# A change to a kernel

A Trainium2 kernel in Tile for eight cores. Each change is traced through the code before it is run; then its result is given, and at the end why.

## The inputs

From the reference program:

~~~python
D_MODEL = 2048
BATCH = 1
SEQ = 512
DEPTH = 1
N_META = 16
GRID_W = 64
Q_BLOCK = 128
HEAD_DIM = 128
MIX_WIDTH = D_MODEL
A_WIDTH = MIX_WIDTH // 2
A_HEADS = A_WIDTH // HEAD_DIM
A_KV_HEADS = 2
A_GROUP = A_HEADS // A_KV_HEADS
B_WIDTH = MIX_WIDTH - A_WIDTH
B_V_DIM = HEAD_DIM
B_QK_DIM = HEAD_DIM // 2
B_HEADS = B_WIDTH // B_V_DIM
ROPE_THETA = 10000.0
NORM_EPS = 1e-6
A_Q_COLS = A_HEADS * HEAD_DIM
A_KV_COLS = A_KV_HEADS * HEAD_DIM
A_GATE_COLS = A_WIDTH
B_QK_COLS = B_HEADS * 2 * B_QK_DIM
B_V_COLS = B_HEADS * B_V_DIM
B_GATE_COLS = B_WIDTH
IN_PROJ_SIZES = (A_Q_COLS, A_KV_COLS, A_KV_COLS, A_GATE_COLS,
                 B_QK_COLS, B_QK_COLS, B_V_COLS, B_GATE_COLS)
IN_PROJ_WIDTH = sum(IN_PROJ_SIZES)
SPLIT_POINTS = tuple(int(c) for c in np.cumsum(IN_PROJ_SIZES)[:-1])
kernel_name = "hybrid_gqa_axial_diffattn_alibi_sandwich"
_drawn_inputs = setup_float32
def setup_float32(seed: int = 0) -> dict:
    key = jax.random.key(0)
    ks = jax.random.split(key, 13)
    f32 = jnp.float32
    return {
        "x": jax.random.normal(ks[0], (BATCH, SEQ, D_MODEL), f32),
        "meta_tokens": jax.random.normal(ks[1], (N_META, D_MODEL), f32),
        "pre_norm_g": 1.0 + 0.02 * jax.random.normal(ks[2], (DEPTH, D_MODEL), f32),
        "w_in": jax.random.normal(ks[3], (DEPTH, D_MODEL, IN_PROJ_WIDTH), f32) * D_MODEL ** -0.5,
        "q_norm_g": 1.0 + 0.02 * jax.random.normal(ks[4], (DEPTH, HEAD_DIM), f32),
        "k_norm_g": 1.0 + 0.02 * jax.random.normal(ks[5], (DEPTH, HEAD_DIM), f32),
        "lambda_q1": 0.1 * jax.random.normal(ks[6], (DEPTH, B_QK_DIM), f32),
        "lambda_k1": 0.1 * jax.random.normal(ks[7], (DEPTH, B_QK_DIM), f32),
        "lambda_q2": 0.1 * jax.random.normal(ks[8], (DEPTH, B_QK_DIM), f32),
        "lambda_k2": 0.1 * jax.random.normal(ks[9], (DEPTH, B_QK_DIM), f32),
        "subln_g": 1.0 + 0.02 * jax.random.normal(ks[10], (DEPTH, B_V_DIM), f32),
        "w_out": jax.random.normal(ks[11], (DEPTH, MIX_WIDTH, D_MODEL), f32) * MIX_WIDTH ** -0.5,
        "post_norm_g": 1.0 + 0.02 * jax.random.normal(ks[12], (DEPTH, D_MODEL), f32),
    }
def setup_float32(seed=0):
    import zlib
    import numpy as np
    out = dict(_drawn_inputs(seed))
    spreads = {}
    factors = {'q_norm_g': 25.986,
     'k_norm_g': 21.807,
     'lambda_q1': 3.014,
     'lambda_k2': 8.0,
     'subln_g': 9.347,
     'post_norm_g': 35.769}
    for name, (base, spread) in spreads.items():
        noise = np.random.default_rng([zlib.crc32(name.encode()), seed]).standard_normal(out[name].shape)
        drawn = base * np.exp(spread * noise) if base else spread * noise
        out[name] = __import__('jax').numpy.asarray(drawn.astype(out[name].dtype))
    for name, factor in factors.items():
        out[name] = (out[name] * factor).astype(out[name].dtype)
    return out
def setup_inputs():
    return {k: jnp.asarray(v).astype(jnp.bfloat16) for k, v in setup_float32(0).items()}
~~~

## The kernel

This version passes the check below.

~~~python
import math
import numpy as np
import concourse.bass as bass
import concourse.tile as tile
from concourse import mybir
from concourse.masks import make_identity
BF = mybir.dt.bfloat16
F32 = mybir.dt.float32
ACT = mybir.ActivationFunctionType
ALU = mybir.AluOpType
AX = mybir.AxisListType
G = [list(range(8))]
EPS = 1e-6
D = 2048
KT = 16
NB = 4
QA, KA, VA, GA, QB, KB, VB, GB = 0, 1024, 1280, 1536, 2560, 3584, 4608, 5632
def input_shard_spec():
    eight = ("core_a", "core_b", "hbm")
    return {"w_out": (None, None, eight), "post_norm_g": (None, eight), "meta_tokens": (eight, None)}
def rope_tables():
    inv = 10000.0 ** (-np.arange(0, 64, 2, dtype=np.float32) / 64.0)
    t = np.arange(512)
    row = (t // 64).astype(np.float32)[:, None] * inv[None]
    col = (t % 64).astype(np.float32)[:, None] * inv[None]
    ang = np.concatenate([row, col], 1)
    both = np.stack([np.cos(ang), np.sin(ang)], 0).astype(np.float32)
    return both.reshape(2, 4, 128, 64).transpose(2, 0, 1, 3).copy()
def kernel(tc, ins, outs):
    nc = tc.nc
    E = mybir.EngineType
    SYNC = mybir.DependencyInfo(mybir.DependencyClass.Sync, mybir.DependencyReason.DATA)
    def after(a, b):
        tc.add_manual_dep(a.ins, b.ins.name, SYNC, reason="order")
    x = ins["x"][0]
    w = ins["w_in"][0].rearrange("(t p) c -> p t c", p=128)
    w_out = ins["w_out"][0].rearrange("(t p) c -> p t c", p=128)
    out = outs[0][0]
    rope_d = nc.inline_tensor(rope_tables(), name="rope_tab")
    slope_d = nc.inline_tensor(
        (-(2.0 ** -(np.arange(8, dtype=np.float32) + 1.0))).reshape(8, 1).astype(np.float32), name="slope_tab"
    )
    with (
        tc.sbuf_pool(name="c", bufs=1) as cp,
        tc.sbuf_pool(name="wk", bufs=2) as wp,
        tc.tile_pool(name="tp", bufs=2, space=bass.MemoryType.PSUM) as tpp,
        tc.tile_pool(name="mm", bufs=3, space=bass.MemoryType.PSUM) as mmp,
        tc.tile_pool(name="sp", bufs=1, space=bass.MemoryType.PSUM) as spp,
    ):
        hs = [cp.tile([128, 4, 64], BF, name=f"hs{c}") for c in range(4)]
        hms = cp.tile([128, KT, 2], BF, name="hms")
        hmr = cp.tile([128, 8, KT, 2], BF, name="hmr")
        hc = [cp.tile([128, 4, 512], BF, name=f"hc{c}") for c in range(4)]
        kvm = cp.tile([128, 5, 64], BF, name="kvm")
        kvall = cp.tile([128, 8, 5, 64], BF, name="kvall")
        obs = [cp.tile([128, 2, 128], BF, name=f"obs{b}") for b in range(2)]
        obr = [cp.tile([128, 8, 2, 128], BF, name=f"obr{b}") for b in range(2)]
        oas = [cp.tile([128, 128], BF, name=f"oas{b}") for b in range(NB)]
        oar = [cp.tile([128, 8, 128], BF, name=f"oar{b}") for b in range(NB)]
        sss = [cp.tile([128, 1], F32, name=f"sss{b}") for b in range(NB)]
        ssr = [cp.tile([128, 8, 1], F32, name=f"ssr{b}") for b in range(NB)]
        fs = [cp.tile([128, 256], BF, name=f"fs{b}") for b in range(NB)]
        fr = [cp.tile([128, 8, 256], BF, name=f"fr{b}") for b in range(NB)]
        shared = hc + [hmr, kvall] + obr + oar + ssr + fr
        with (
            tc.manual_schedule(),
            tc.collective(replica_groups=G, shared_outs=[t[:] for t in shared], sems=len(shared) + 1) as cc,
        ):
            kernel_body(nc, tc, cc, ins, after, x, w, w_out, out, rope_d, slope_d, cp, wp, tpp, mmp, spp,
                        hs, hms, hc, hmr, kvm, kvall, obs, obr, oas, oar, sss, ssr, fs, fr)
def kernel_body(nc, tc, cc, ins, after, x, w, w_out, out, rope_d, slope_d, cp, wp, tpp, mmp, spp,
                hs, hms, hc, hmr, kvm, kvall, obs, obr, oas, oar, sss, ssr, fs, fr):
    sem_i = [0]
    local = cc.sems[-1]
    ninc = nc.gpsimd.remote_dma_broadcast_local_sem_inc
    def bcast(dst, src, pat):
        sem = cc.sems[sem_i[0]]
        sem_i[0] += 1
        inc = cc.remote_dma_broadcast_einops(dst, src, remote_sem=sem, repeat=pat)
        cc.wait_inc(sem, inc, acquire=[dst])
    nc.scalar.preload_act_table_set("natural_log_exp_and_others")
    xs = cp.tile([66, D], BF, name="xs")
    pid = nc.sync.partition_id()
    nc.sync.dma_start(out=xs[0:64, :], in_=x[bass.ds(pid * 64, 64), :])
    nc.scalar.dma_start(out=xs[64:66, :], in_=ins["meta_tokens"][:, :])
    g16 = cp.tile([128, 128], BF, name="g16")
    nc.vector.memset(g16[:], 0.0)
    nc.scalar.dma_start(out=g16[0:16, :], in_=ins["pre_norm_g"][0].rearrange("(t p) -> t p", p=128))
    dpid = nc.vector.partition_id()
    apid = nc.scalar.partition_id()
    wkv = cp.tile([128, KT, 192], BF, name="wkv")
    wq = {n: cp.tile([128, KT, 128], BF, name=f"w{n}") for n in ("kb", "qb", "qa", "gb", "ga")}
    wo = cp.tile([128, KT, 256], BF, name="wo")
    xcol = cp.tile([128, 4, 256], BF, name="xcol")
    kvoff = KA + (pid // 4) * 128 + ((pid // 2) % 2) * 256 + (pid % 2) * 64
    for h in range(2):
        k = slice(8 * h, 8 * h + 8)
        nc.sync.dma_start(out=wkv[:, k, 64:192], in_=w[:, k, bass.ds(VB + pid * 128, 128)])
        nc.sync.dma_start(out=wkv[:, k, 0:64], in_=w[:, k, bass.ds(kvoff, 64)])
    ident = cp.tile([128, 128], BF, name="ident")
    ones = cp.tile([128, 128], BF, name="ones")
    make_identity(nc, ident[:])
    gain = cp.tile([128, 2, 128], BF, name="gain")
    rope = cp.tile([128, 2, 4, 64], F32, name="rope")
    lamv = cp.tile([128, 4, 64], BF, name="lamv")
    subc = cp.tile([128, 1], BF, name="subc")
    slope = cp.tile([128, 1], F32, name="slope")
    pg = cp.tile([128, 256], BF, name="pg")
    mT = cp.tile([128, KT, 128], BF, name="mT")
    nc.gpsimd.memset(mT[:], 0.0)
    nc.gpsimd.memset(ones[:], 1.0)
    epsc = cp.tile([128, 1], F32, name="epsc")
    nc.vector.memset(epsc[:], EPS)
    def rsqrt(dst, src, n):
        t = wp.tile([src.shape[0], src.shape[1]], F32, name="rs_t")
        nc.scalar.activation(t[:], src, ACT.Ln, bias=epsc[0 : src.shape[0], 0:1], scale=1.0 / n)
        nc.scalar.activation(dst, t[:], ACT.Exp, scale=-0.5)
    gT = cp.tile([128, KT], BF, name="gT")
    pt = tpp.tile([128, 128], BF, name="pt")
    nc.tensor.transpose(pt[:], g16[:], ident[:])
    nc.vector.tensor_copy(gT[:], pt[:, 0:KT])
    ssx = cp.tile([66, 2], F32, name="ssx")
    rx = cp.tile([66, 2], F32, name="rx")
    xq = cp.tile([66, 2, 1024], BF, name="xq")
    nc.scalar.activation(xq[:, 0, :], xs[:, 0:1024], ACT.Square, accum_out=ssx[:, 0:1])
    nc.vector.tensor_tensor_reduce(out=xq[:, 1, :], in0=xs[:, 1024:2048], in1=xs[:, 1024:2048], scale=1.0 / D, scalar=EPS, op0=ALU.mult, op1=ALU.add, accum_out=ssx[:, 1:2])
    nc.scalar.activation(rx[:, 0:1], ssx[:, 0:1], ACT.Ln, bias=ssx[:, 1:2], scale=1.0 / D)
    nc.scalar.activation(rx[:, 1:2], rx[:, 0:1], ACT.Exp, scale=-0.5)
    dh = cp.tile([66, 66], BF, name="dh")
    dl = cp.tile([66, 66], BF, name="dl")
    nc.vector.tensor_scalar(out=dh[:], in0=ident[0:66, 0:66], scalar1=rx[:, 1:2], scalar2=None, op0=ALU.mult)
    nc.vector.scalar_tensor_tensor(out=dl[:], in0=ident[0:66, 0:66], scalar=rx[:, 1:2], in1=dh[:], op0=ALU.mult, op1=ALU.subtract)
    ev = None
    for c in range(4):
        pt = tpp.tile([128, 4, 66], F32, name="pt") if c < 2 else mmp.tile([128, 4, 66], F32, name="mm")
        for i in range(4):
            kt = 4 * c + i
            nc.tensor.matmul(pt[:, i, :], lhsT=xs[:, 128 * kt : 128 * kt + 128], rhs=dh[:], start=True, stop=False)
            nc.tensor.matmul(pt[:, i, :], lhsT=xs[:, 128 * kt : 128 * kt + 128], rhs=dl[:], start=False, stop=True)
        ev = nc.vector.tensor_tensor(out=hs[c][:], in0=pt[:, :, 0:64], in1=gT[:, 4 * c : 4 * c + 4].unsqueeze(2).broadcast_to([128, 4, 64]), op=ALU.mult)
        nc.vector.tensor_tensor(out=hms[:, 4 * c : 4 * c + 4, :], in0=pt[:, :, 64:66], in1=gT[:, 4 * c : 4 * c + 4].unsqueeze(2).broadcast_to([128, 4, 2]), op=ALU.mult)
        sem = cc.sems[sem_i[0]]
        sem_i[0] += 1
        inc = 0
        for i in range(4):
            inc += cc.remote_dma_broadcast_einops(hc[c][:, i, :].rearrange("p (r f) -> p r f", r=8), hs[c][:, i, :], remote_sem=sem, repeat="R p f -> S p R f", local_sem=local)
        cc.wait_inc(sem, inc, acquire=[hc[c][:]])
    bcast(hmr[:], hms[:], "R p k f -> S p R k f")
    ld = []
    def load(o, i):
        d = nc.sync.dma_start(out=o, in_=i)
        if len(ld) < 3:
            after(d, ev)
        else:
            after(d, ld[-3])
        ld.append(d)
    load(slope[:], slope_d[bass.ds(pid, 1), 0].partition_broadcast(128))
    load(rope[:], rope_d[:, :, :, :])
    for n, o in (("kb", KB), ("qb", QB), ("gb", GB), ("qa", QA), ("ga", GA)):
        for h in range(2):
            k = slice(8 * h, 8 * h + 8)
            load(wq[n][:, k, :], w[:, k, bass.ds(o + pid * 128, 128)])
        if n == "gb":
            nc.sync.dma_start(out=subc[:], in_=ins["subln_g"][0].rearrange("(p f) -> p f", f=1))
            nc.sync.dma_start(out=pg[:], in_=ins["post_norm_g"][0].partition_broadcast(128))
    for h in range(2):
        load(wo[:, 8 * h : 8 * h + 8, :], w_out[:, 8 * h : 8 * h + 8, :])
    load(xcol[:], x[:, bass.ds(pid * 256, 256)].rearrange("(j p) c -> p j c", p=128))
    nc.gpsimd.dma_start(out=gain[:, 0, :], in_=ins["q_norm_g"][0].partition_broadcast(128))
    nc.gpsimd.dma_start(out=gain[:, 1, :], in_=ins["k_norm_g"][0].partition_broadcast(128))
    for i, n in enumerate(("lambda_q1", "lambda_k1", "lambda_q2", "lambda_k2")):
        nc.gpsimd.dma_start(out=lamv[:, i, :], in_=ins[n][0].partition_broadcast(128))
    dist = cp.tile([128, 912], F32, name="dist")
    biasT = cp.tile([128, 912], F32, name="biasT")
    nc.gpsimd.iota(dist[:], pattern=[[-1, 912]], base=400, channel_multiplier=1, allow_small_or_imprecise_dtypes=True)
    qz = [cp.tile([128, 512], BF, name=f"qz{i}") for i in range(2)]
    nc.gpsimd.memset(qz[0][64:128, :], 0.0)
    nc.gpsimd.memset(qz[1][0:64, :], 0.0)
    nc.gpsimd.tensor_scalar(out=dist[:], in0=dist[:], scalar1=slope[:, 0:1], scalar2=0.0, op0=ALU.mult, op1=ALU.add)
    cg = cp.tile([128, 2, 4, 128], F32, name="cg")
    sg = cp.tile([128, 2, 4, 128], F32, name="sg")
    gq = cp.tile([128, 2, 128], F32, name="gq")
    gn = cp.tile([128, 2, 128], F32, name="gn")
    sc = (1.0 / math.sqrt(128.0), 1.0)
    for i in range(2):
        nc.gpsimd.tensor_scalar(out=gq[:, i, :], in0=gain[:, i, :], scalar1=sc[i], scalar2=0.0, op0=ALU.mult, op1=ALU.add)
        nc.gpsimd.tensor_scalar(out=gn[:, i, :], in0=gain[:, i, :], scalar1=-sc[i], scalar2=0.0, op0=ALU.mult, op1=ALU.add)
        for a in range(2):
            for b in range(2):
                o = slice(64 * a + 32 * b, 64 * a + 32 * b + 32)
                p = slice(64 * a + 32 * (1 - b), 64 * a + 32 * (1 - b) + 32)
                t = slice(32 * a, 32 * a + 32)
                nc.gpsimd.tensor_tensor(out=cg[:, i, :, o], in0=rope[:, 0, :, t], in1=gq[:, i, o].unsqueeze(1).broadcast_to([128, 4, 32]), op=ALU.mult)
                g_ = gn if b == 0 else gq
                nc.gpsimd.tensor_tensor(out=sg[:, i, :, o], in0=rope[:, 1, :, t], in1=g_[:, i, p].unsqueeze(1).broadcast_to([128, 4, 32]), op=ALU.mult)
    vB = cp.tile([128, 5, 128], BF, name="vB")
    kv = spp.tile([128, 3, 512], F32, name="s")
    kvo = [kv[:, j // 2, 192 * (j % 2) : 192 * (j % 2) + 192] for j in range(5)]
    for c in range(4):
        for j in range(4):
            for i in range(4):
                kt = 4 * c + i
                nc.tensor.matmul(kvo[j], lhsT=hc[c][:, i, 128 * j : 128 * j + 128], rhs=wkv[:, kt, :], start=kt == 0 and j % 2 == 0, stop=kt == KT - 1, skip_group_check=True)
    nc.vector.tensor_copy(mT[:, :, 0:16].rearrange("p k (r t) -> p r k t", r=8), hmr[:])
    for kt in range(KT):
        nc.tensor.matmul(kvo[4], lhsT=mT[:, kt, :], rhs=wkv[:, kt, :], start=kt == 0, stop=kt == KT - 1, skip_group_check=True)
    for j in range(5):
        nc.scalar.activation(kvm[:, j, :], kvo[j][:, 0:64], ACT.Copy)
    bcast(kvall[:], kvm[:], "R p j f -> S p R j f")
    cc.wait_inc(local, 16 * ninc, acquire_for_writing=[t[:] for t in hs], block_collective=True)
    for j in range(5):
        nc.vector.tensor_copy(vB[:, j, :], kvo[j][:, 64:192])
    kT = cp.tile([128, 528], BF, name="kT")
    def chpass(n, meta=False, ps=None, half=None):
        if ps is None:
            ps = mmp.tile([128, 512], F32, name="mm")
        pm = mmp.tile([128, 16], F32, name="mm") if meta else None
        for kt in range(KT) if half is None else range(8 * half, 8 * half + 8):
            nc.tensor.matmul(ps[:], lhsT=wq[n][:, kt, :], rhs=hc[kt // 4][:, kt % 4, :], start=kt == 0, stop=kt == KT - 1)
        if meta:
            for kt in range(KT):
                nc.tensor.matmul(pm[:], lhsT=wq[n][:, kt, :], rhs=mT[:, kt, 0:16], start=kt == 0, stop=kt == KT - 1)
        return ps, pm
    ps, pm = chpass("kb", True)
    nc.vector.tensor_copy(kT[:, 0:16], pm[:])
    nc.vector.tensor_copy(kT[:, 16:528], ps[:])
    nc.vector.scalar_tensor_tensor(out=biasT[:], in0=dist[:], scalar=-1.0, in1=dist[:], op0=ALU.mult, op1=ALU.min)
    dots = cp.tile([128, 2], F32, name="dots")
    lamj = cp.tile([128, 64], F32, name="lamj")
    for i in range(2):
        nc.vector.tensor_tensor_reduce(out=lamj[:], in0=lamv[:, 2 * i, :], in1=lamv[:, 2 * i + 1, :], scale=1.0, scalar=0.0, op0=ALU.mult, op1=ALU.add, accum_out=dots[:, i : i + 1])
    elam = cp.tile([128, 2], F32, name="elam")
    nc.scalar.activation(elam[:], dots[:], ACT.Exp)
    nlam = cp.tile([128, 1], F32, name="nlam")
    nc.vector.scalar_tensor_tensor(out=nlam[:], in0=elam[:, 1:2], scalar=-0.2, in1=elam[:, 0:1], op0=ALU.add, op1=ALU.subtract)
    subs = cp.tile([128, 1], F32, name="subs")
    ps, _ = chpass("qb")
    nc.vector.tensor_scalar(out=qz[0][0:64, :], in0=ps[0:64, :], scalar1=0.125, scalar2=None, op0=ALU.mult)
    nc.scalar.activation(qz[1][64:128, :], ps[64:128, :], ACT.Copy, scale=0.125)
    def rope_apply(dst, src, which):
        u = wp.tile([128, 4, 128], F32, name="ru")
        v = wp.tile([128, 4, 128], F32, name="rv")
        nc.gpsimd.tensor_tensor(out=u[:], in0=src, in1=cg[:, which], op=ALU.mult)
        s4 = src.rearrange("p j (a b c) -> p (j a) b c", a=2, b=2)
        v4 = v[:].rearrange("p j (a b c) -> p (j a) b c", a=2, b=2)
        g4 = sg[:, which].rearrange("p j (a b c) -> p (j a) b c", a=2, b=2)
        for i in range(2):
            nc.gpsimd.tensor_tensor(out=v4[:, :, i, :], in0=s4[:, :, 1 - i, :], in1=g4[:, :, i, :], op=ALU.mult)
        nc.gpsimd.tensor_tensor(out=dst, in0=u[:], in1=v[:], op=ALU.add)
    qaT = cp.tile([128, 512], BF, name="qaT")
    qss = cp.tile([128, 4], F32, name="qss")
    qrr = cp.tile([128, 4], F32, name="qrr")
    qn = cp.tile([128, 4, 128], F32, name="qn")
    qr = cp.tile([128, 4, 128], BF, name="qr")
    qst = {}
    def qa_pass(j):
        if j == 0:
            qst["ps"] = mmp.tile([128, 4, 128], F32, name="mm")
        ps = qst["ps"]
        for kt in range(KT):
            nc.tensor.matmul(ps[:, j, :], lhsT=hc[kt // 4][:, kt % 4, 128 * j : 128 * j + 128], rhs=wq["qa"][:, kt, :], start=kt == 0, stop=kt == KT - 1)
    def qa_norm():
        ps = qst["ps"]
        for j in range(4):
            qsq = wp.tile([128, 128], F32, name="qsq")
            nc.scalar.activation(qsq[:], ps[:, j, :], ACT.Square, accum_out=qss[:, j : j + 1])
        rsqrt(qrr[:], qss[:], 128.0)
        nc.vector.tensor_tensor(out=qn[:], in0=ps[:], in1=qrr[:].unsqueeze(2).broadcast_to([128, 4, 128]), op=ALU.mult)
        rope_apply(qr[:], qn[:], 0)
    def qa_xpose():
        pt = tpp.tile([128, 4, 128], BF, name="pt")
        for j in range(4):
            nc.tensor.transpose(pt[:, j, :], qr[:, j, :], ident[:])
        nc.vector.tensor_copy(qaT[:].rearrange("p (j t) -> p j t", j=4), pt[:])
    kaT = cp.tile([128, 528], BF, name="kaT")
    vA = cp.tile([128, 5, 128], BF, name="vA")
    kss = cp.tile([128, 5], F32, name="kss")
    krr = cp.tile([128, 5], F32, name="krr")
    kn = cp.tile([128, 5, 128], F32, name="kn")
    kr = cp.tile([128, 5, 128], BF, name="kr")
    def va_prep():
        g4 = (apid // 4) * 4
        for i in range(2):
            nc.scalar.activation(vA[:, :, 64 * i : 64 * i + 64], kvall[:, bass.ds(g4 + 2 + i, 1), :, :].rearrange("p o j f -> p (o j) f"), ACT.Copy)
    def ka_norm():
        g4 = (apid // 4) * 4
        for j in range(5):
            ksq = wp.tile([128, 2, 64], F32, name="ksq")
            nc.scalar.activation(ksq[:], kvall[:, bass.ds(g4, 2), j, :], ACT.Square, accum_out=kss[:, j : j + 1])
        rsqrt(krr[:], kss[:], 128.0)
    def ka_rope():
        d4 = (dpid // 4) * 4
        for i in range(2):
            nc.vector.tensor_tensor(
                out=kn[:, :, 64 * i : 64 * i + 64],
                in0=kvall[:, bass.ds(d4 + i, 1), :, :].rearrange("p o j f -> p (o j) f"),
                in1=krr[:].unsqueeze(2).broadcast_to([128, 5, 64]),
                op=ALU.mult,
            )
        rope_apply(kr[:, 0:4, :], kn[:, 0:4, :], 1)
        nc.gpsimd.tensor_tensor(out=kr[:, 4, :], in0=kn[:, 4, :], in1=gq[:, 1, :], op=ALU.mult)
    def ka_xpose():
        pt = tpp.tile([128, 5, 128], BF, name="pt")
        for j in range(5):
            nc.tensor.transpose(pt[:, j, :], kr[:, j, :], ident[:])
        nc.vector.tensor_copy(kaT[:, 16:528].rearrange("p (j t) -> p j t", j=4), pt[:, 0:4, :])
        nc.vector.tensor_copy(kaT[:, 0:16], pt[:, 4, 0:16])
    gate = {n: cp.tile([128, 512], BF, name=f"gate_{n}") for n in ("gb", "ga")}
    gtmp = [cp.tile([128, 512], F32, name=f"ge{i}") for i in range(2)]
    def gfin1(n):
        e = gtmp[n == "ga"]
        nc.scalar.activation(e[:], gp[n][:], ACT.Exp, scale=-1.0)
        nc.vector.tensor_scalar(out=e[:], in0=e[:], scalar1=1.0e30, scalar2=1.0, op0=ALU.min, op1=ALU.add)
        nc.scalar.activation(e[:], e[:], ACT.Ln)
        nc.scalar.activation(e[:], e[:], ACT.Exp, scale=-1.0)
    def gfin2(n, scale):
        e = gtmp[n == "ga"]
        if scale is not None:
            nc.vector.scalar_tensor_tensor(out=gate[n][:], in0=gp[n][:], scalar=scale, in1=e[:], op0=ALU.mult, op1=ALU.mult)
        else:
            nc.vector.tensor_tensor(out=gate[n][:], in0=gp[n][:], in1=e[:], op=ALU.mult)
    def xp(a):
        pt = tpp.tile([128, 5, 128], BF, name="pt")
        nc.tensor.transpose(pt[:, 4, :], a[:, 0:128], ident[:])
        for t in range(4):
            nc.tensor.transpose(pt[:, t, :], a[:, 16 + 128 * t : 144 + 128 * t], ident[:])
        aT = wp.tile([128, 5, 128], BF, name="aT")
        nc.vector.tensor_copy(aT[:], pt[:])
        return aT
    def pv(aT, v):
        po = mmp.tile([128, 128], F32, name="mm")
        for t in range(5):
            nc.tensor.matmul(po[:], lhsT=v[:, t, :], rhs=aT[:, t, :], start=t == 0, stop=t == 4)
        return po
    state = {}
    def sb(b):
        q = slice(128 * b, 128 * b + 128)
        s = spp.tile([128, 1536], F32, name="s")
        nc.tensor.matmul(s[:, 0:512], lhsT=qz[0][:, q], rhs=kT[:, 0:512], start=True, stop=True)
        nc.tensor.matmul(s[:, 512:528], lhsT=qz[0][:, q], rhs=kT[:, 512:528], start=True, stop=True)
        nc.tensor.matmul(s[:, 528:1024], lhsT=qz[1][:, q], rhs=kT[:, 0:496], start=True, stop=True, skip_group_check=True)
        nc.tensor.matmul(s[:, 1024:1056], lhsT=qz[1][:, q], rhs=kT[:, 496:528], start=True, stop=True)
        bias = biasT[:, 384 - 128 * b : 384 - 128 * b + 528]
        nm = wp.tile([128, 2], F32, name="nm")
        l = wp.tile([128, 2], F32, name="l")
        p = []
        for i in range(2):
            sbt = wp.tile([128, 528], F32, name=f"sb{i}")
            nc.vector.tensor_tensor_reduce(out=sbt[:], in0=s[:, 528 * i : 528 * i + 528], in1=bias, scale=-1.0, scalar=3.0e38, op0=ALU.add, op1=ALU.min, accum_out=nm[:, i : i + 1])
            pi = wp.tile([128, 528], BF, name=f"p{i}")
            nc.scalar.activation(pi[:], sbt[:], ACT.Exp, bias=nm[:, i : i + 1], scale=-1.0, accum_out=l[:, i : i + 1])
            p.append(pi)
        state["bp", b] = (p, l)
    def smb(b):
        p, l = state["bp", b]
        rl = wp.tile([128, 2], F32, name="rl")
        c2 = wp.tile([128, 1], F32, name="c2")
        nc.vector.reciprocal(rl[:], l[:])
        nc.vector.tensor_scalar(out=c2[:], in0=rl[:, 1:2], scalar1=nlam[:, 0:1], scalar2=None, op0=ALU.mult)
        nc.vector.tensor_scalar(out=p[0][:], in0=p[0][:], scalar1=rl[:, 0:1], scalar2=None, op0=ALU.mult)
        a = wp.tile([128, 528], BF, name="a")
        nc.vector.scalar_tensor_tensor(out=a[:], in0=p[1][:], scalar=c2[:, 0:1], in1=p[0][:], op0=ALU.mult, op1=ALU.add)
        state["b", b] = a
    o2s = [cp.tile([128, 128], BF, name=f"o2{b}") for b in range(NB)]
    oraw = [cp.tile([128, 128], F32, name=f"oraw{b}") for b in range(NB)]
    def tb(b):
        state["bt", b] = xp(state["b", b])
    def pb(b):
        q = slice(128 * b, 128 * b + 128)
        po = pv(state["bt", b], vB)
        nc.scalar.activation(o2s[b][:], po[:], ACT.Square)
        nc.vector.tensor_tensor(out=oraw[b][:], in0=po[:], in1=gate["gb"][:, q], op=ALU.mult)
    def nb(b):
        q = slice(128 * b, 128 * b + 128)
        pss = mmp.tile([128, 128], F32, name="mm")
        nc.tensor.matmul(pss[:], lhsT=ones[:], rhs=o2s[b][:], start=True, stop=True)
        ro = wp.tile([128, 128], F32, name="ro")
        rsqrt(ro[:], pss[:], 128.0)
        nc.gpsimd.tensor_tensor(out=obs[b // 2][:, b % 2, :], in0=oraw[b][:], in1=ro[:], op=ALU.mult)
    def sa(b):
        q = slice(128 * b, 128 * b + 128)
        if b % 2 == 0:
            state["s"] = spp.tile([128, 1536], F32, name="s")
        s = state["s"]
        if b % 2 == 0:
            nc.tensor.matmul(s[:, 0:512], lhsT=qaT[:, q], rhs=kaT[:, 0:512], start=True, stop=True)
            nc.tensor.matmul(s[:, 512:528], lhsT=qaT[:, q], rhs=kaT[:, 512:528], start=True, stop=True)
        else:
            nc.tensor.matmul(s[:, 528:1024], lhsT=qaT[:, q], rhs=kaT[:, 0:496], start=True, stop=True, skip_group_check=True)
            nc.tensor.matmul(s[:, 1024:1056], lhsT=qaT[:, q], rhs=kaT[:, 496:528], start=True, stop=True)
        sr = s[:, 528 * (b % 2) : 528 * (b % 2) + 528]
        nm = wp.tile([128, 1], F32, name="nma")
        l = wp.tile([128, 1], F32, name="la")
        nc.vector.tensor_reduce(out=nm[:], in_=sr, axis=AX.X, op=ALU.max, negate=True)
        p = wp.tile([128, 528], BF, name="pa")
        nc.scalar.activation(p[:], sr, ACT.Exp, bias=nm[:, 0:1], accum_out=l[:])
        state["ap", b] = (p, l)
    def sma(b):
        p, l = state["ap", b]
        rl = wp.tile([128, 1], F32, name="rla")
        nc.vector.reciprocal(rl[:], l[:])
        nc.vector.tensor_scalar(out=p[:], in0=p[:], scalar1=rl[:, 0:1], scalar2=None, op0=ALU.mult)
        state["a", b] = p
    def ta(b):
        state["at", b] = xp(state["a", b])
    def pa(b):
        q = slice(128 * b, 128 * b + 128)
        po = pv(state["at", b], vA)
        nc.vector.tensor_tensor(out=oas[b][:], in0=po[:], in1=gate["ga"][:, q], op=ALU.mult)
        bcast(oar[b][:], oas[b][:], "R p q -> S p R q")
    def op_b(b):
        if b % 2 == 0:
            state["y", b // 2] = mmp.tile([128, 2, 256], F32, name="mm")
        py = state["y", b // 2][:, b % 2, :]
        for r in range(8):
            nc.tensor.matmul(py, lhsT=obr[b // 2][:, r, b % 2, :], rhs=wo[:, 8 + r, :], start=r == 0 and b % 2 == 0, stop=False, skip_group_check=True)
    def op_a(b):
        py = state["y", b // 2][:, b % 2, :]
        for r in range(8):
            nc.tensor.matmul(py, lhsT=oar[b][:, r, :], rhs=wo[:, r, :], start=False, stop=r == 7, skip_group_check=True)
        ysq = wp.tile([128, 256], F32, name="ysq")
        nc.scalar.activation(ysq[:], py, ACT.Square, accum_out=sss[b][:])
        bcast(ssr[b][:], sss[b][:], "R p f -> S p R f")
        yp = wp.tile([128, 256], F32, name="yp")
        nc.vector.tensor_tensor(out=yp[:], in0=py, in1=pg[:], op=ALU.mult)
        state["yp", b] = yp
    def fin(b):
        yss = wp.tile([128, 1], F32, name="yss")
        yr = wp.tile([128, 1], F32, name="yr")
        nc.vector.tensor_reduce(out=yss[:], in_=ssr[b][:, :, 0], axis=AX.X, op=ALU.add)
        rsqrt(yr[:], yss[:], float(D))
        nc.vector.scalar_tensor_tensor(out=fs[b][:], in0=state["yp", b][:], scalar=yr[:, 0:1], in1=xcol[:, b, :], op0=ALU.mult, op1=ALU.add)
        bcast(fr[b][:], fs[b][:], "R p f -> S p R f")
        nc.sync.dma_start(out=out[128 * b : 128 * b + 128, :], in_=fr[b][:].rearrange("p r f -> p (r f)"))
    gp = {}
    def gpiece(n, i):
        if i == 0:
            gp[n] = mmp.tile([128, 512], F32, name="mm")
        for kt in range(4 * i, 4 * i + 4):
            nc.tensor.matmul(gp[n][:], lhsT=wq[n][:, kt, :], rhs=hc[kt // 4][:, kt % 4, :], start=kt == 0, stop=kt == KT - 1)
    gpiece("gb", 0)
    sb(0)
    gpiece("gb", 1)
    gpiece("gb", 2)
    smb(0)
    sb(1)
    gpiece("gb", 3)
    tb(0)
    qa_pass(0)
    nc.vector.tensor_scalar(out=subs[:], in0=subc[:], scalar1=0.8, scalar2=None, op0=ALU.mult)
    gfin1("gb")
    smb(1)
    gfin2("gb", subs[:, 0:1])
    qa_pass(1)
    pb(0)
    sb(2)
    qa_pass(2)
    tb(1)
    nb(0)
    qa_pass(3)
    qa_norm()
    pb(1)
    smb(2)
    gpiece("ga", 0)
    ka_norm()
    sb(3)
    gpiece("ga", 1)
    tb(2)
    ka_rope()
    nb(1)
    bcast(obr[0][:], obs[0][:], "R p h q -> S p R h q")
    gpiece("ga", 2)
    pb(2)
    smb(3)
    va_prep()
    qa_xpose()
    gpiece("ga", 3)
    nb(2)
    tb(3)
    ka_xpose()
    gfin1("ga")
    pb(3)
    sa(0)
    sa(1)
    gfin2("ga", None)
    nb(3)
    bcast(obr[1][:], obs[1][:], "R p h q -> S p R h q")
    sma(0)
    op_b(0)
    ta(0)
    sma(1)
    op_b(1)
    pa(0)
    ta(1)
    sa(2)
    sa(3)
    pa(1)
    op_b(2)
    sma(2)
    op_a(0)
    ta(2)
    sma(3)
    op_a(1)
    pa(2)
    ta(3)
    op_b(3)
    pa(3)
    fin(0)
    op_a(2)
    fin(1)
    op_a(3)
    fin(2)
    fin(3)
~~~

## The check

Each version is built for the chip and then run in the instruction-level simulator with its race detector on. The run must end, and the outputs must be finite and agree with the reference within bounds. A version can fail by a data race, a semaphore race, a deadlock, NaN or inf, wrong values, a read of memory that it has not written, or a refusal by the build. The simulator fills memory that was never written with NaN and refuses most reads of bytes that still belong to an earlier tile. Tile gives a tile its slot at its first write; tiles of one tag take their slots in the order in which the code first writes them, while other ready work may be reordered; a deadlock over slots is found when the kernel is built.

## Change 1, to the kernel above

~~~diff
--- before.py
+++ after.py
@@ -156,7 +156,7 @@
         ld.append(d)
     load(slope[:], slope_d[bass.ds(pid, 1), 0].partition_broadcast(128))
     load(rope[:], rope_d[:, :, :, :])
-    for n, o in (("kb", KB), ("qb", QB), ("gb", GB), ("qa", QA), ("ga", GA)):
+    for n, o in (("kb", KB), ("qb", QB), ("qa", QA), ("gb", GB), ("ga", GA)):
         for h in range(2):
             k = slice(8 * h, 8 * h + 8)
             load(wq[n][:, k, :], w[:, k, bass.ds(o + pid * 128, 128)])
@@ -210,33 +210,6 @@
     cc.wait_inc(local, 16 * ninc, acquire_for_writing=[t[:] for t in hs], block_collective=True)
     for j in range(5):
         nc.vector.tensor_copy(vB[:, j, :], kvo[j][:, 64:192])
-    kT = cp.tile([128, 528], BF, name="kT")
-    def chpass(n, meta=False, ps=None, half=None):
-        if ps is None:
-            ps = mmp.tile([128, 512], F32, name="mm")
-        pm = mmp.tile([128, 16], F32, name="mm") if meta else None
-        for kt in range(KT) if half is None else range(8 * half, 8 * half + 8):
-            nc.tensor.matmul(ps[:], lhsT=wq[n][:, kt, :], rhs=hc[kt // 4][:, kt % 4, :], start=kt == 0, stop=kt == KT - 1)
-        if meta:
-            for kt in range(KT):
-                nc.tensor.matmul(pm[:], lhsT=wq[n][:, kt, :], rhs=mT[:, kt, 0:16], start=kt == 0, stop=kt == KT - 1)
-        return ps, pm
-    ps, pm = chpass("kb", True)
-    nc.vector.tensor_copy(kT[:, 0:16], pm[:])
-    nc.vector.tensor_copy(kT[:, 16:528], ps[:])
-    nc.vector.scalar_tensor_tensor(out=biasT[:], in0=dist[:], scalar=-1.0, in1=dist[:], op0=ALU.mult, op1=ALU.min)
-    dots = cp.tile([128, 2], F32, name="dots")
-    lamj = cp.tile([128, 64], F32, name="lamj")
-    for i in range(2):
-        nc.vector.tensor_tensor_reduce(out=lamj[:], in0=lamv[:, 2 * i, :], in1=lamv[:, 2 * i + 1, :], scale=1.0, scalar=0.0, op0=ALU.mult, op1=ALU.add, accum_out=dots[:, i : i + 1])
-    elam = cp.tile([128, 2], F32, name="elam")
-    nc.scalar.activation(elam[:], dots[:], ACT.Exp)
-    nlam = cp.tile([128, 1], F32, name="nlam")
-    nc.vector.scalar_tensor_tensor(out=nlam[:], in0=elam[:, 1:2], scalar=-0.2, in1=elam[:, 0:1], op0=ALU.add, op1=ALU.subtract)
-    subs = cp.tile([128, 1], F32, name="subs")
-    ps, _ = chpass("qb")
-    nc.vector.tensor_scalar(out=qz[0][0:64, :], in0=ps[0:64, :], scalar1=0.125, scalar2=None, op0=ALU.mult)
-    nc.scalar.activation(qz[1][64:128, :], ps[64:128, :], ACT.Copy, scale=0.125)
     def rope_apply(dst, src, which):
         u = wp.tile([128, 4, 128], F32, name="ru")
         v = wp.tile([128, 4, 128], F32, name="rv")
@@ -305,6 +278,37 @@
             nc.tensor.transpose(pt[:, j, :], kr[:, j, :], ident[:])
         nc.vector.tensor_copy(kaT[:, 16:528].rearrange("p (j t) -> p j t", j=4), pt[:, 0:4, :])
         nc.vector.tensor_copy(kaT[:, 0:16], pt[:, 4, 0:16])
+    kT = cp.tile([128, 528], BF, name="kT")
+    def chpass(n, meta=False, ps=None, half=None):
+        if ps is None:
+            ps = mmp.tile([128, 512], F32, name="mm")
+        pm = mmp.tile([128, 16], F32, name="mm") if meta else None
+        for kt in range(KT) if half is None else range(8 * half, 8 * half + 8):
+            nc.tensor.matmul(ps[:], lhsT=wq[n][:, kt, :], rhs=hc[kt // 4][:, kt % 4, :], start=kt == 0, stop=kt == KT - 1)
+        if meta:
+            for kt in range(KT):
+                nc.tensor.matmul(pm[:], lhsT=wq[n][:, kt, :], rhs=mT[:, kt, 0:16], start=kt == 0, stop=kt == KT - 1)
+        return ps, pm
+    ps, pm = chpass("kb", True)
+    nc.vector.tensor_copy(kT[:, 0:16], pm[:])
+    nc.vector.tensor_copy(kT[:, 16:528], ps[:])
+    nc.vector.scalar_tensor_tensor(out=biasT[:], in0=dist[:], scalar=-1.0, in1=dist[:], op0=ALU.mult, op1=ALU.min)
+    dots = cp.tile([128, 2], F32, name="dots")
+    lamj = cp.tile([128, 64], F32, name="lamj")
+    for i in range(2):
+        nc.vector.tensor_tensor_reduce(out=lamj[:], in0=lamv[:, 2 * i, :], in1=lamv[:, 2 * i + 1, :], scale=1.0, scalar=0.0, op0=ALU.mult, op1=ALU.add, accum_out=dots[:, i : i + 1])
+    elam = cp.tile([128, 2], F32, name="elam")
+    nc.scalar.activation(elam[:], dots[:], ACT.Exp)
+    nlam = cp.tile([128, 1], F32, name="nlam")
+    nc.vector.scalar_tensor_tensor(out=nlam[:], in0=elam[:, 1:2], scalar=-0.2, in1=elam[:, 0:1], op0=ALU.add, op1=ALU.subtract)
+    subs = cp.tile([128, 1], F32, name="subs")
+    ps, _ = chpass("qb")
+    ka_norm()
+    ka_rope()
+    va_prep()
+    qa_pass(0)
+    nc.vector.tensor_scalar(out=qz[0][0:64, :], in0=ps[0:64, :], scalar1=0.125, scalar2=None, op0=ALU.mult)
+    nc.scalar.activation(qz[1][64:128, :], ps[64:128, :], ACT.Copy, scale=0.125)
     gate = {n: cp.tile([128, 512], BF, name=f"gate_{n}") for n in ("gb", "ga")}
     gtmp = [cp.tile([128, 512], F32, name=f"ge{i}") for i in range(2)]
     def gfin1(n):
@@ -369,32 +373,30 @@
         q = slice(128 * b, 128 * b + 128)
         po = pv(state["bt", b], vB)
         nc.scalar.activation(o2s[b][:], po[:], ACT.Square)
-        nc.vector.tensor_tensor(out=oraw[b][:], in0=po[:], in1=gate["gb"][:, q], op=ALU.mult)
+        nc.vector.tensor_copy(oraw[b][:], po[:])
     def nb(b):
         q = slice(128 * b, 128 * b + 128)
         pss = mmp.tile([128, 128], F32, name="mm")
         nc.tensor.matmul(pss[:], lhsT=ones[:], rhs=o2s[b][:], start=True, stop=True)
         ro = wp.tile([128, 128], F32, name="ro")
         rsqrt(ro[:], pss[:], 128.0)
+        nc.gpsimd.tensor_tensor(out=oraw[b][:], in0=oraw[b][:], in1=gate["gb"][:, q], op=ALU.mult)
         nc.gpsimd.tensor_tensor(out=obs[b // 2][:, b % 2, :], in0=oraw[b][:], in1=ro[:], op=ALU.mult)
-    def sa(b):
-        q = slice(128 * b, 128 * b + 128)
-        if b % 2 == 0:
-            state["s"] = spp.tile([128, 1536], F32, name="s")
-        s = state["s"]
-        if b % 2 == 0:
-            nc.tensor.matmul(s[:, 0:512], lhsT=qaT[:, q], rhs=kaT[:, 0:512], start=True, stop=True)
-            nc.tensor.matmul(s[:, 512:528], lhsT=qaT[:, q], rhs=kaT[:, 512:528], start=True, stop=True)
-        else:
-            nc.tensor.matmul(s[:, 528:1024], lhsT=qaT[:, q], rhs=kaT[:, 0:496], start=True, stop=True, skip_group_check=True)
-            nc.tensor.matmul(s[:, 1024:1056], lhsT=qaT[:, q], rhs=kaT[:, 496:528], start=True, stop=True)
-        sr = s[:, 528 * (b % 2) : 528 * (b % 2) + 528]
-        nm = wp.tile([128, 1], F32, name="nma")
-        l = wp.tile([128, 1], F32, name="la")
-        nc.vector.tensor_reduce(out=nm[:], in_=sr, axis=AX.X, op=ALU.max, negate=True)
-        p = wp.tile([128, 528], BF, name="pa")
-        nc.scalar.activation(p[:], sr, ACT.Exp, bias=nm[:, 0:1], accum_out=l[:])
-        state["ap", b] = (p, l)
+    def sa(pair):
+        s = spp.tile([128, 1536], F32, name="s")
+        q = [slice(128 * b, 128 * b + 128) for b in (2 * pair, 2 * pair + 1)]
+        nc.tensor.matmul(s[:, 0:512], lhsT=qaT[:, q[0]], rhs=kaT[:, 0:512], start=True, stop=True)
+        nc.tensor.matmul(s[:, 512:528], lhsT=qaT[:, q[0]], rhs=kaT[:, 512:528], start=True, stop=True)
+        nc.tensor.matmul(s[:, 528:1024], lhsT=qaT[:, q[1]], rhs=kaT[:, 0:496], start=True, stop=True, skip_group_check=True)
+        nc.tensor.matmul(s[:, 1024:1056], lhsT=qaT[:, q[1]], rhs=kaT[:, 496:528], start=True, stop=True)
+        for i in range(2):
+            sr = s[:, 528 * i : 528 * i + 528]
+            nm = wp.tile([128, 1], F32, name="nma")
+            l = wp.tile([128, 1], F32, name="la")
+            nc.vector.tensor_reduce(out=nm[:], in_=sr, axis=AX.X, op=ALU.max, negate=True)
+            p = wp.tile([128, 528], BF, name="pa")
+            nc.scalar.activation(p[:], sr, ACT.Exp, bias=nm[:, 0:1], accum_out=l[:])
+            state["ap", 2 * pair + i] = (p, l)
     def sma(b):
         p, l = state["ap", b]
         rl = wp.tile([128, 1], F32, name="rla")
@@ -438,76 +440,70 @@
             gp[n] = mmp.tile([128, 512], F32, name="mm")
         for kt in range(4 * i, 4 * i + 4):
             nc.tensor.matmul(gp[n][:], lhsT=wq[n][:, kt, :], rhs=hc[kt // 4][:, kt % 4, :], start=kt == 0, stop=kt == KT - 1)
-    gpiece("gb", 0)
     sb(0)
-    gpiece("gb", 1)
-    gpiece("gb", 2)
+    qa_pass(1)
+    qa_pass(2)
     smb(0)
     sb(1)
-    gpiece("gb", 3)
-    tb(0)
-    qa_pass(0)
-    nc.vector.tensor_scalar(out=subs[:], in0=subc[:], scalar1=0.8, scalar2=None, op0=ALU.mult)
-    gfin1("gb")
-    smb(1)
-    gfin2("gb", subs[:, 0:1])
-    qa_pass(1)
-    pb(0)
-    sb(2)
-    qa_pass(2)
-    tb(1)
-    nb(0)
     qa_pass(3)
     qa_norm()
+    tb(0)
+    gpiece("gb", 0)
+    smb(1)
+    pb(0)
+    gpiece("gb", 1)
+    sb(2)
+    ka_xpose()
+    tb(1)
+    gpiece("gb", 2)
     pb(1)
+    gpiece("gb", 3)
     smb(2)
+    nc.vector.tensor_scalar(out=subs[:], in0=subc[:], scalar1=0.8, scalar2=None, op0=ALU.mult)
+    sb(3)
+    gfin1("gb")
+    qa_xpose()
+    tb(2)
     gpiece("ga", 0)
-    ka_norm()
-    sb(3)
-    gpiece("ga", 1)
-    tb(2)
-    ka_rope()
+    gfin2("gb", subs[:, 0:1])
+    pb(2)
+    smb(3)
+    nb(0)
     nb(1)
     bcast(obr[0][:], obs[0][:], "R p h q -> S p R h q")
+    gpiece("ga", 1)
+    sa(0)
+    tb(3)
     gpiece("ga", 2)
-    pb(2)
-    smb(3)
-    va_prep()
-    qa_xpose()
+    pb(3)
+    nb(2)
     gpiece("ga", 3)
-    nb(2)
-    tb(3)
-    ka_xpose()
     gfin1("ga")
-    pb(3)
-    sa(0)
-    sa(1)
-    gfin2("ga", None)
+    sma(0)
+    sma(1)
     nb(3)
     bcast(obr[1][:], obs[1][:], "R p h q -> S p R h q")
-    sma(0)
+    ta(0)
+    ta(1)
+    gfin2("ga", None)
     op_b(0)
-    ta(0)
-    sma(1)
     op_b(1)
     pa(0)
-    ta(1)
-    sa(2)
-    sa(3)
     pa(1)
+    sa(1)
     op_b(2)
+    op_a(0)
+    op_a(1)
     sma(2)
-    op_a(0)
+    sma(3)
     ta(2)
-    sma(3)
-    op_a(1)
-    pa(2)
     ta(3)
     op_b(3)
+    pa(2)
     pa(3)
     fin(0)
     op_a(2)
+    op_a(3)
     fin(1)
-    op_a(3)
     fin(2)
     fin(3)
~~~

### Trace

1. Hunks, in order.
- Loads: the tuple becomes `kb, qb, qa, gb, ga`; touches `wq["qa"]`, `wq["gb"]`, and the place of the `subc`/`pg` loads.
- The block from `kT` to the `qz` copies moves below `ka_xpose`.
- `ka_norm`, `ka_rope`, `va_prep` and `qa_pass(0)` now stand between `chpass("qb")` and the `qz` copies.
- `pb` copies `po` into `oraw`; `nb` multiplies by `gate["gb"]` on GpSimd, in place.
- `sa(b)` becomes `sa(pair)`, one `s` tile and two softmax halves per call.
- The final call list is reordered: tags `mm` (3), `pt` (2), `s` (1), `aT`, `pa`, `la`, `a`, `p0/p1`, `yp` (2 each); order of the broadcasts.

2. Loads. Each weight is still written in two halves `k = 0:8, 8:16`, with the same offset pairs (`QA`, `GB`). `after(d, ld[-3])` only points to earlier entries, so the dependency graph has no cycle. `subc` and `pg` are still loaded under `n == "gb"`. First uses are `qa_pass(0)` and `gpiece("gb", 0)`, both later. Closed by `load(wq[n][:, k, :], ...)`.

3. Moved block: is any name used before it is defined or written? `rope_apply` reads `cg`, `sg`, written by GpSimd far above. `ka_norm` reads `kvall`, sent by the earlier `bcast(kvall[:], kvm[:], ...)` with `acquire=[dst]`. `ka_rope` reads `krr` from `ka_norm`, and `gq`. `qa_pass` uses `qst`, defined above the moved block, and its `ps` is local, so the outer `ps` of `chpass("qb")` still reaches the `qz` copies. Slot `krr` indices: `j = 0, 2, 4` fill `kss[:, j]` before `rsqrt(krr[:], kss[:], 128.0)`. No unwritten read.

4. The `qz` halves: `qz[0][0:64]` comes from `ps`, `qz[0][64:128]` from memset; mirrored for `qz[1]`. Both precede `sb(0)`. `biasT` is written from `dist` before `sb(0)`; `nlam` before `smb(0)`. Closed.

5. `pb`/`nb`: `nc.vector.tensor_copy(oraw[b][:], po[:])` reads one PSUM tensor into F32 SBUF, legal. `nc.gpsimd.tensor_tensor(out=oraw[b][:], in0=oraw[b][:], in1=gate["gb"][:, q], ...)` has SBUF operands only; the Trainium skill forbids GpSimd only PSUM here, and neither `oraw` nor `gate` is PSUM. Who writes `gate["gb"]` first? `gfin2("gb", ...)` stands before `nb(0)`; `pb(0)` and `pb(1)`, which run before it, no longer read the gate. `subs` is written before `gfin2`. The second GpSimd product reads the same partitions, and Tile tracks the write-read pair. The value is `po * gate * ro` as before.

6. `sa(pair)`: the columns are 0:528 and 528:1056. `s` is 1536 F32, 6144 bytes, three banks. Matmuls end at 512, 528, 1024, 1056: none crosses a bank. The start at 528 clears flags in bank 1, while 512:528 is already a finished one-matmul group; data stays. Calls are `sa(0)` and `sa(1)`, giving `state["ap", 0..3]`; `sma(0..3)` find them. `qaT`, `kaT` come from `qa_xpose`, `ka_xpose`, both before `sa(0)`; `qr` comes from `qa_norm`, `kr` from `ka_rope`.

7. Tag `mm`, three slots. Live sets in code order:
- `qb` tile and QA: 2; the `qz` copies free the first.
- QA ends in `qa_norm`, before `gpiece("gb", 0)`.
- GB with `po0`, then `po1`: 2.
- GB and GA at `gpiece("ga", 0)`: 2; `gfin2("gb")` frees GB.
- GA with `po2`, `pss0`, `pss1`, `po3`, `pss2`, `pss3`, each short: with overlap a third slot suffices, and each is freed by readers already written.
- `gfin2("ga", None)` frees GA before `op_b(0)`.
- Y0, `po(0)`, `po(1)`, then Y1; Y0 ends in `op_a(1)`; then Y1 with `po(2)`, `po(3)`.
Would strict rotation break GB, `po0`, `po1`, GA? The language describes a free pool, and the original holds GA across more than three later tiles, so rotation does not apply. Closed.

8. Tags `s`, `pt`, `aT`, `a`, `p0`, `l`. `s` order: `sb(0..3)`, `sa(0)`, `sa(1)`; each is read inside its own call. `pt` is drained in the call that fills it. `aT`: tb0/pb0, tb1/pb1, tb2/pb2, tb3/pb3, then ta0, ta1, pa0, pa1, then ta2, ta3, pa2, pa3: at most two live. `pa`: the third is first written in `sa(1)`, after `ta(0)` and `ta(1)` read the first two. `a`: `tb(b)` precedes `smb(b+1)` or leaves one live. All close.

9. Tag `yp`, two slots. Order is `op_a(0)`, `op_a(1)`, `fin(0)`, `op_a(2)`, `op_a(3)`, `fin(1)`. yp2 takes the slot of yp0, whose reader `in0=state["yp", b][:]` in `fin(0)` is earlier. yp3 needs the slot of yp1, but the reader of yp1 is in `fin(1)`, written after the `yp` write of `op_a(3)` on the same engine. Is that a cycle?
If VectorE must keep code order, yes: yp3 waits for `fin(1)`, queued behind it. If ready work may pass a write that lacks a slot, no: `fin(1)` needs `ssr[1]`, `yss`, `yr`, `xcol` and yp1, none produced by `op_a(3)`. The stated rule binds only first writes of one tag to code order; `fin(1)` writes no `yp`. It can be placed first, and yp3 follows. What `tc.manual_schedule()` fixes is not shown, so this is the main risk, not a certain fault.

10. Is anything that `fin(1)` needs behind yp3? Its `fs[1]` broadcast follows `bcast(ssr[3])`, which needs only `ysq`/`sss[3]` from ScalarE, independent of yp3. `py` of `op_a(3)` needs Y1 and `oar[3]`, both earlier. `yss`, `yr`, `rs_t` alternate on two slots with readers in the same call. So `fin(1)` can complete without yp3.

11. Broadcasts: four `hc`, `hmr`, `kvall`, two `obr`, four each of `oar`, `ssr`, `fr`: 20 receivers and 20 semaphores, plus `local`. Each still gets its own index in trace order, equal on all cores. `bcast(obr[0])` follows `nb(0)`, `nb(1)`; `bcast(obr[1])` follows `nb(2)`, `nb(3)`. Closed.

12. Accumulation of Y: `op_b(0)` starts the bank, `op_b(1)` finds clear flags and overwrites, and `op_a(0)`, `op_a(1)` add. Y1 likewise: `op_b(2)`, `op_b(3)`, `op_a(2)`, `op_a(3)`. The Trainium skill's PSUM page allows this for disjoint columns with one `first_mm`. QA groups in one bank run one after another, each finished before the next start. `op_b(3)` comes before `op_a(3)`, as needed.

13. Weighing. Values, sources, semaphores and PSUM groups close. The one place that could fail is the `yp` slot in `op_a(3)` before `fin(1)`, a build-time deadlock if per-engine code order is strict. Its blocked reader is independent work, which the stated scheduling rule lets run earlier. The forecast is a pass; the riskiest access is the yp3 write, closed by `fin(1)` needing nothing from `op_a(3)`.

Verdict before the run: it passes the check (chance of passing: 62 in 100).

### Result

The version deadlocked.

~~~text
concourse.bass_interp.DeadlockException: Deadlock detected!
Tile yp_1079 (needed by I-1080, InstTensorTensor from kernel.py::427) is waiting for a slot of tag 'yp' (without tag= or offset=, a tile's tag is its name) of pool 'wk' (bufs=2); all of that tag's slots are held by yp_1065, yp_993.
If the tiles on a line above must be live at the same time, raise bufs= for their tag or give some of them another tag.
Core 0, ins I-1083, InstTensorReduce from kernel.py::432 deadlocked waiting for instruction I-1080, InstTensorTensor from kernel.py::427 to start in instruction I-1083
Core 0, ins I-1085, InstActivation from kernel.py::116 deadlocked waiting for instruction I-1083, InstTensorReduce from kernel.py::432 to complete in instruction I-1085
Core 0, ins I-1086, InstActivation from kernel.py::117 deadlocked waiting for instruction I-1085, InstActivation from kernel.py::116 to complete in instruction I-1086
Core 0, ins I-1087, InstTensorScalarPtr from kernel.py::434 deadlocked waiting for instruction I-1086, InstActivation from kernel.py::117 to complete in instruction I-1087
Core 0, ins I-1087, InstTensorScalarPtr from kernel.py::434 deadlocked waiting for instruction I-1083, InstTensorReduce from kernel.py::432 to start in instruction I-1087
Core 0, ins I-1088, InstRemoteDMABroadcastHostgenTriggerAnt from kernel.py::79 deadlocked waiting for instruction I-1087, InstTensorScalarPtr from kernel.py::434 to complete in instruction I-1088
Core 0, ins I-1089, InstRemoteWaitInc from kernel.py::80 deadlocked waiting for instruction I-1088, InstRemoteDMABroadcastHostgenTriggerAnt from kernel.py::79 to complete in instruction I-1089
Core 0, ins I-1090, InstDMACopy from kernel.py::436 deadlocked waiting for instruction I-1089, InstRemoteWaitInc from kernel.py::80 to complete in instruction I-1090
Core 0, ins I-1093, InstTensorReduce from kernel.py::432 deadlocked waiting for instruction I-1083, InstTensorReduce from kernel.py::432 to start in instruction I-1093
[cut]
~~~

## Trying a fix

Step 9 found this fault. The first write of `yp_1079`, `I-1080`, is `op_a(3)`; `yp_993` and `yp_1065` are the tiles of blocks 1 and 2. `I-1083` is `fin(1)`, held behind it on VectorE. A third slot is needed; separate tags keep the changed call order.

~~~diff
--- before.py
+++ after.py
@@ -424,5 +424,5 @@
         nc.scalar.activation(ysq[:], py, ACT.Square, accum_out=sss[b][:])
         bcast(ssr[b][:], sss[b][:], "R p f -> S p R f")
-        yp = wp.tile([128, 256], F32, name="yp")
+        yp = wp.tile([128, 256], F32, name=f"yp{b % 2}")
         nc.vector.tensor_tensor(out=yp[:], in0=py, in1=pg[:], op=ALU.mult)
         state["yp", b] = yp
~~~

Blocks 0 and 2 share tag `yp0`, blocks 1 and 3 share `yp1`, with two slots each, so none of the four tiles waits for a slot and `fin(1)` follows `op_a(3)` freely. The cost is two more slots of 1 KiB per partition. A rough count of about 190 KiB stays under the usable 208 KiB. A second fault hidden by the deadlock is the larger risk; the other tags appear to free their slots in code order. Chance of passing: 88 in 100.

The patched version passed the check.

The run confirms that the patch cures the fault: the version builds and passes, though the patched version was not run on a chip. No order is added, and the changed call order is kept. What it gives up is two more 1 KiB slots per partition. The 190 KiB total is a rough count that the run bounds only by fitting. Calling `fin(1)` before `op_a(3)` is another place to mend.

## Why change 1 failed

The rule that decides the case: in this kernel, traced under `tc.manual_schedule()`, a VectorE instruction waits for the earlier one on its engine to start, even if that one lacks a slot. The message shows this rule at work, though it does not name its source. The passing kernel called `fin(1)` before `op_a(3)`, which protected the same two-slot lines. A deadlock over slots is found when the kernel is built, so nothing reaches a chip.

The trace in hindsight. Step 9 found the exact place and the exact cycle, then dismissed it: "`fin(1)` writes no `yp`. It can be placed first, and yp3 follows." It assumed, unchecked, that ready VectorE work passes an earlier VectorE write that has no slot. The general allowance for reordering was applied although the code prints `tc.manual_schedule()`, a sign that the written order may be the schedule on each engine. The starting kernel also pointed to it: its tail is `op_a(2)`, `fin(1)`, `op_a(3)`, with two `yp` slots.

Step 10 is true of data dependences, but its conclusion that `fin(1)` can complete without yp3 is false, since the block comes from engine order. Step 13 inherits the error in calling the version a pass; its condition, a deadlock "if per-engine code order is strict", was the outcome.

Steps 8 and 11 hold on a recount: 20 shared buffers, and at most two live tiles of each of the tags `aT`, `pa`, `a`, `p0` and `p1` in the printed order. Step 3 lists only `j = 0, 2, 4` for `kss[:, j]`; the loop in `ka_norm` is `range(5)`, so all five columns are filled and the conclusion of that step stands. The patched version, which keeps the changed order, passed, so the check found no second fault behind the first.

To carry over. When a change reorders calls under `tc.manual_schedule()`, list for each tag the first writes and last reads in code order. When all slots of a tag are held, the readers of at least one of the tiles that hold them, and all that those readers wait for, must not be queued behind the next tile's first write. With two slots and readers on the engine that writes, the last reader of one of the two live tiles must be written before the third tile's first write.
